# A change to a kernel

A Trainium2 kernel in raw Bass. Each change is traced through the code before it is run; then its result is given, and at the end why.

## The inputs

From the reference program:

~~~python
D_MODEL = 1024
BATCH = 1
SEQ = 256
DEPTH = 1
D_MIX = D_MODEL
D_ATT = D_MIX // 2
ATT_HEAD_DIM = 64
ATT_HEADS = D_ATT // ATT_HEAD_DIM
D_MLSTM = D_MIX - D_ATT
MLSTM_HEADS = 4
MLSTM_HEAD_DIM = D_MLSTM // MLSTM_HEADS
IN_WIDTH = 3 * D_ATT + 4 * D_MLSTM + 2 * MLSTM_HEADS
MOBA_BLOCK = 256
MOBA_TOPK = 3
MOBA_Q_CHUNK = 32
ROPE_THETA = 10000.0
MLSTM_CHUNK = 128
CONV_WIDTH = 4
N_GROUPS = 4
EXPERTS_PER_GROUP = 8
N_EXPERTS = N_GROUPS * EXPERTS_PER_GROUP
TOP_K_EXPERTS = 2
D_EXPERT = 512
MOE_BLOCK_ROWS = 256
NORM_EPS = 1e-6
NEG_INF = -1e30
DEPTH_2 = 2
N_MEM = 256
EPS = 1e-6
SEQ_WIDTH = 2 * D_MODEL
XA_HEADS = 4
XA_HEAD_DIM = D_MODEL // XA_HEADS
XA_WIDTH = XA_HEADS * XA_HEAD_DIM
MIX_WIDTH = SEQ_WIDTH + XA_WIDTH
GLA_HEADS = 4
GLA_DK = (D_MODEL // 2) // GLA_HEADS
GLA_DV = SEQ_WIDTH // GLA_HEADS
GLA_RANK = 16
GLA_TAU = 16.0
GLA_CHUNK = 64
S5_GROUP = 16
S5_GROUPS = SEQ_WIDTH // S5_GROUP
S5_STATE = 64
S5_CHUNK = 128
S5_DT_MIN = 1e-3
S5_DT_MAX = 1e-1
def setup_inputs(seed=0):
    out = dict(first_inputs(seed))
    for name, value in second_inputs(seed + 1).items():
        if name != "x":
            out[name + "_2"] = value
    return out
def setup_inputs(seed=0):
    import zlib
    import numpy as np
    out = dict(_drawn_inputs(seed))
    spreads = {}
    factors = {'norm1_g': 5.428,
     'conv_b': 8.0,
     'attn_out_g': 7.101,
     'mlstm_out_g': 8.0,
     'norm2_g': 3.912,
     'b_rg': 8.0,
     'b_re': 7.808,
     'norm_w_2': 3.109,
     'mem_norm_w_2': 8.0,
     'gla_gate_bias_2': 2.916,
     'gla_out_norm_w_2': 6.811,
     's5_lam_re_2': 200.0,
     's5_b_glu_2': 64.0,
     'final_norm_w_2': 22.489,
     's5_lam_im_2': 25.304,
     's5_log_step_2': 27.68,
     's5_b_re_2': 35.664,
     's5_b_im_2': 35.544,
     's5_c_re_2': 35.08,
     's5_c_im_2': 35.136}
    for name, (base, spread) in spreads.items():
        noise = np.random.default_rng([zlib.crc32(name.encode()), seed]).standard_normal(out[name].shape)
        drawn = base * np.exp(spread * noise) if base else spread * noise
        out[name] = jnp.asarray(drawn.astype(out[name].dtype))
    for name, factor in factors.items():
        out[name] = (out[name] * factor).astype(out[name].dtype)
    return out
~~~

## The kernel

This version passes the check below. Parts that the changes do not touch are left out, as marked.

~~~python
from contextlib import ExitStack
import numpy as np
import concourse.bass as bass
from concourse import mybir
F32 = mybir.dt.float32
F32R = mybir.dt.float32r
BF16 = mybir.dt.bfloat16
I32 = mybir.dt.int32
U32 = mybir.dt.uint32
ALU = mybir.AluOpType
ACT = mybir.ActivationFunctionType
AX = mybir.AxisListType.X
P = 128
# ... lines 14 to 20 left out
RING = 3
TILE = 4096
PI = 3.1415925
TWO_PI = 2.0 * np.pi
# ... lines 25 to 28 left out
FRONT = ("A0", "A2", "A1", "A3", "Q", "K", "V", "U0", "A4", "U1", "A5", "VM", "OM", "A6", "A7", "M0", "A8", "A9",
# ... lines 30 to 32 left out
T_END_FIRST = len(FRONT)
T_GLA = T_END_FIRST + 1
T_GLA_OUT = T_GLA + 14
T_S5 = T_GLA_OUT + 6
# ... lines 37 to 64 left out
class Core:
    def __init__(self, nc, ctx, dram):
        self.nc, self.ctx, self.dram = nc, ctx, dram
        self.ring = self.sb("ring", [P, RING, TILE])
# ... lines 69 to 71 left out
        self.hT = self.sb("hT", [P, KD, TOK])
# ... lines 73 to 79 left out
        self.landed = [self.sem(f"weights_landed_{j}") for j in range(RING)]
        self.tile_done = self.sem("tile_done")
        self.stage_sems = []
    def sb(self, name, shape, dt=F32, ctx=None):
        return (ctx or self.ctx).enter_context(self.nc.sbuf_tensor(name, shape, dt))
    def sem(self, name):
        if self.stage_sems is None:
            return self.ctx.enter_context(self.nc.semaphore(name))
        self.stage_sems.append(self.nc.alloc_semaphore(name))
        return self.stage_sems[-1]
# ... lines 90 to 113 left out
def bc(ap, axis, n):
    ap = ap.unsqueeze(axis)
    shape = list(ap.shape)
    shape[axis] = n
    return ap.broadcast_to(shape)
def stream(k, sp, used_from, used_to):
    n0, n1 = used_from + RING, min(used_to + RING, T_END)
    def load(n, j):
        sp.wait_ge(k.tile_done, n - (RING - 1))
        sp.dma_start(k.ring[:, j, :], k.dram["weights"][n]).then_inc(k.landed[j], 16)
    body = (n1 - n0) // RING
    if body > 1:
        with sp.Fori(0, body) as i:
            for j in range(RING):
                sp.wait_ge(k.tile_done, i * RING + (n0 + j - (RING - 1)))
                sp.dma_start(k.ring[:, (n0 + j) % RING, :],
                             k.dram["weights"][bass.ds(i * RING + (n0 + j), 1)].rearrange("a p n -> (a p) n")
                             ).then_inc(k.landed[(n0 + j) % RING], 16)
        n0 += body * RING
    for n in range(n0, n1):
        load(n, n % RING)
# ... lines 135 to 144 left out
def range_reduce(dve, r, n, ang):
    dve.tensor_scalar(n, ang, 1.0 / TWO_PI, ROUND, ALU.mult, ALU.add)
    dve.drain()
    dve.tensor_scalar(n, n, -ROUND, None, ALU.add)
    dve.drain()
    dve.scalar_tensor_tensor(out=r, in0=n, scalar=-TWO_PI_A, in1=ang, op0=ALU.mult, op1=ALU.add)
    dve.drain()
    dve.scalar_tensor_tensor(out=r, in0=n, scalar=-TWO_PI_B, in1=r, op0=ALU.mult, op1=ALU.add)
    dve.drain()
    dve.scalar_tensor_tensor(out=r, in0=n, scalar=-TWO_PI_C, in1=r, op0=ALU.mult, op1=ALU.add)
    dve.drain()
    return dve.tensor_scalar(r, r, PI, -PI, ALU.min, ALU.max)
def quarter_turn(dve, r, n, angle):
    dve.tensor_scalar(n, angle, PI / 2, -TWO_PI, ALU.is_gt, ALU.mult)
    dve.tensor_scalar(r, angle, float(np.pi / 2), None, ALU.add)
    dve.drain()
    dve.tensor_tensor(r, r, n, ALU.add)
    dve.drain()
    return dve.tensor_scalar(r, r, PI, -PI, ALU.min, ALU.max)
class TwoBanks:
# ... lines 165 to 182 left out
    def full(self, p):
        if self.tile(p) is not None:
            return self.k.tile_done, self.tile(p) + 1
# ... lines 186 to 218 left out
        last = pe.matmul(banks.bank(p)[:, f:f + 1], part[:, f * P:(f + 1) * P], k.c("quarters")[:, 0:1],
                         start=True, stop=True)
# ... lines 221 to 226 left out
def stage_mix(k, a):
    nc, d = k.nc, k.dram
    with ExitStack() as ctx:
        sb = lambda n, s, dt=F32: k.sb(n, s, dt, ctx=ctx)
# ... lines 231 to 245 left out
        ang, red, redc, turns = (r1[:, 1024 + 64 * i:1088 + 64 * i].rearrange("p (t n) -> p t n", t=TT) for i in range(4))
# ... lines 247 to 282 left out
        with nc.Block() as block:
            @block.sync
            def _(sp):
# ... lines 286 to 308 left out
            def _(pe):
# ... lines 310 to 460 left out
            def _(act):
# ... lines 462 to 550 left out
            def _(pool):
                pool.memset(q4[:], 0.0).then_inc(q4_zeroed, 1)
                pool.wait_ge(x_summed, TT)
                rsqrt_mean(k, pool, rstd_x[:], ss_x[:], D).then_inc(x_rstd_ready, 1)
                pool.wait_ge(mem_summed, TT)
                rsqrt_mean(k, pool, rstd_m[:], ss_m[:], D).then_inc(mem_rstd_ready, 1)
                for i, (heads, width) in enumerate(((slice(0, 8), 64), (slice(8, 12), 128))):
                    pool.wait_ge(squares, i + 1)
                    pool.tensor_scalar(hr[:, :, heads], hs[:, :, heads], 1.0 / width, EPS, ALU.mult, ALU.add)
                    pool.drain()
                    for t in range(TT):
                        last = pool.tensor_tensor(out=hr[:, t, heads], in0=hr[:, t, heads],
                                                  in1=k.c("minus_half")[:, heads], op=ALU.pow)
                    last.then_inc(rstd_ready, 1)
            @block.vector
            def _(dve):
# ... lines 567 to 809 left out
def load_expert(k, sp, a, e, j):
    for h in range(2):
        at = slice(h * TILE // 2, (h + 1) * TILE // 2)
        ring = a["ring2"] if e == 0 else k.ring
        sp.dma_start(ring[:, j, at], k.dram["experts"][3 * e + j][:, at]).then_inc(a["expert_landed"][e][j][h], 16)
def stage_route(k, a):
    with ExitStack() as ctx:
        sb = lambda name, s, dt=F32: k.sb(name, s, dt, ctx=ctx)
# ... lines 818 to 836 left out
        with k.nc.Block() as block:
            @block.sync
            def _(sp):
# ... lines 840 to 857 left out
            def _(pe):
# ... lines 859 to 900 left out
            def _(pool):
                pool.memset(a["y"][:], 0.0)
                pool.memset(a["selT"][:], 0.0)
                pool.drain()
                pool.sem_inc(zeroed, 1)
                pool.wait_ge(summed, TT)
                rsqrt_mean(k, pool, rstd[:], ss[:], D).then_inc(rstd_ready, 1)
            @block.scalar
            def _(act):
# ... lines 910 to 932 left out
            def _(dve):
# ... lines 934 to 1020 left out
def stage_experts(k, a):
    S2, HALF = 2 * SLOTS, TILE // 2
    with ExitStack() as ctx:
        sb = lambda name, s, dt=F32: k.sb(name, s, dt, ctx=ctx)
# ... lines 1025 to 1032 left out
        landed, rings = a["expert_landed"], (a["ring2"], k.ring)
# ... lines 1034 to 1042 left out
        with k.nc.Block() as block:
            @block.sync
            def _(sp):
                n_pass = passes(sp)
                def load(b, step, tile):
                    for j in range(3):
                        sp.wait_ge(done, step * 3 + (j + 1 + DONE0))
                        for h in range(2):
                            at = slice(h * HALF, (h + 1) * HALF)
                            sp.dma_start(rings[b][:, j, at], tile(j)[:, at]).then_inc(landed[b][j][h], 16)
# ... lines 1053 to 1065 left out
            def _(pe):
# ... lines 1067 to 1131 left out
            def _(act):
                n_pass = passes(act)
                with act.Fori(0, n_pass) as p:
                    with act.Fori(0, N_EXP // 2) as i:
                        for b in range(2):
                            s = p * N_EXP + i * 2 + b
                            act.wait_ge(done, s * 3 + (2 + DONE0))
                            act.activation(gate[:], h_ps[lower, :], ACT.Silu).then_inc(silu_done, 1)
                            act.wait_ge(selT_done, s + 2)
                            act.copy(selT[:, b, :], selT_ps).then_inc(selT_ready, 1)
                            act.wait_ge(act_turned, s + 1)
                            act.copy(act_t[:], actT_ps).then_inc(act_t_ready, 1)
                            act.wait_ge(done, s * 3 + (3 + DONE0))
                            act.copy(y[:], y_ps).then_inc(y_ready, 1)
            @block.vector
            def _(dve):
# ... lines 1148 to 1176 left out
def stage_first_end(k, a):
    with ExitStack() as ctx:
# ... lines 1179 to 1186 left out
        with k.nc.Block() as block:
            @block.vector
            def _(dve):
# ... lines 1190 to 1209 left out
            def _(act):
                for t in range(TT):
                    for i, (sem, src, junk) in enumerate(((x_ready, k.x, sq), (xg_ready, xg, sq_g))):
                        act.wait_ge(sem, t + 1)
                        act.activation(junk[:, t], src[:, t], ACT.Square, accum_out=ss[:, t, i:i + 1]).then_inc(summed, 1)
                for t in range(TT):
                    act.wait_ge(*((half_done, 1) if t == 0 else (k.tile_done, T_END_FIRST + 1)))
                    act.activation(a["vm"][:, t, 512:1024], k.ps[:, 6 + t, :], ACT.Copy).then_inc(vm_out, 1)
            @block.gpsimd
            def _(pool):
                for t in range(TT):
                    pool.wait_ge(summed, 2 * t + 1)
                    mean, tiny, both, turn_by, keep_by = (stat[:, t, i:i + 1] for i in range(5))
                    pool.tensor_scalar(mean, ss[:, t, 0:1], 1.0 / D, EPS, ALU.mult, ALU.add)
                    pool.drain()
                    pool.tensor_scalar(tiny, mean, EPS, None, ALU.mult)
                    pool.tensor_tensor(out=keep_by, in0=mean, in1=k.c("minus_half")[:, 0:1], op=ALU.pow)
                    pool.wait_ge(summed, 2 * t + 2)
                    pool.tensor_scalar(both, ss[:, t, 1:2], 1.0 / D, None, ALU.mult)
                    pool.drain()
                    pool.tensor_tensor(both, both, tiny, ALU.add)
                    pool.drain()
                    pool.tensor_tensor(out=turn_by, in0=both, in1=k.c("minus_half")[:, 0:1], op=ALU.pow
                                       ).then_inc(rstd_ready, 1)
            @block.tensor
            def _(pe):
                k.wait_tile(pe, T_END_FIRST)
                w = k.slot(T_END_FIRST)
                def memory_half(t, kks):
                    for kk in kks:
                        last = pe.matmul(k.ps[:, 6 + t, :], k.memT[:, kk, t * P:(t + 1) * P], w[:, kk, :],
                                         start=(kk == 0), stop=(kk == KD - 1), skip_group_check=True)
                    return last
                memory_half(0, range(KD)).then_inc(half_done, 1)
                memory_half(1, range(KD // 2))
                for t in range(TT):
                    pe.wait_ge(scaled, t + 1)
                    for f in range(KD):
                        last = pe.transpose(tps[:, t, f // 4, f % 4], xn[:, t, f * P:(f + 1) * P], k.c("ident"))
                        if f % 4 == 3:
                            last.then_inc(turned, 1)
                memory_half(1, range(KD // 2, KD)).then_inc(k.tile_done, 1)
# ... lines 1252 to 1274 left out
class Strassen:
# ... lines 1276 to 1283 left out
    def sum_weights(self, eng, i):
        n = self.first + i
        b11, b12, b21, b22 = self.weights_of(i)
        t1, t2, t4 = self.weight_sums[i % 2]
        eng.wait_ge(self.k.landed[n % RING], 16 * (n // RING + 1))
        if i >= self.fresh:
            eng.wait_ge(self.k.tile_done, n - 1)
# ... lines 1291 to 1295 left out
        eng.tensor_tensor(t4, b21, t2, ALU.subtract).then_inc(self.weights_ready, 1)
    def factors(self, i, rows, row_sums):
# ... lines 1298 to 1300 left out
        t1, t2, t4 = self.weight_sums[i % 2]
# ... lines 1302 to 1312 left out
class GateTiles(Strassen):
    def __init__(self, k, rows, row_sums, weight_sums, ctx):
        super().__init__(k, "glu", T_GLU, weight_sums, 2)
        self.rows, self.row_sums = rows, row_sums
        self.rows_ready, self.bank_done, self.bank_read, self.gate_summed = (
            k.sem(f"glu_{n}") for n in ("rows_ready", "bank_done", "bank_read", "summed"))
# ... lines 1319 to 1326 left out
    def pe_tile(self, pe, i):
# ... lines 1328 to 1332 left out
        for p in self.PRODUCTS:
# ... lines 1334 to 1340 left out
            if p == self.PRODUCTS[-1]:
                last.then_inc(k.tile_done, 1)
# ... lines 1343 to 1362 left out
    def dve_last_bank(self, dve, n):
        c11, c12, _c21, _c22 = self.quarters_of(n)
        dve.wait_ge(self.k.tile_done, self.first + 2 * n + 2)
# ... lines 1366 to 1368 left out
        dve.sem_inc(self.gate_summed, 1)
# ... lines 1370 to 1375 left out
class TokenTiles(Strassen):
    def __init__(self, k, name, first, src, row_sums, weight_sums, quarters, spare):
# ... lines 1378 to 1380 left out
        (self.rows_ready, self.part_done, self.p1_out, self.c11_out, self.u2_out, self.c22_out, self.rest_out) = (
            k.sem(f"{name}_{n}") for n in ("rows_ready", "part_done", "p1_out", "c11_out", "u2_out", "c22_out", "rest_out"))
# ... lines 1383 to 1406 left out
    def pe_second(self, pe, i):
# ... lines 1408 to 1410 left out
        self.pe_products(pe, i, 1, ("p4", "p3"), False).then_inc(self.k.tile_done, 1)
# ... lines 1412 to 1426 left out
    def dve_rest(self, dve, i):
        _c11, c12, c21, _c22 = self.quarters(i)
        dve.wait_ge(self.k.tile_done, self.first + i + 1)
# ... lines 1430 to 1432 left out
class OutProjection(Strassen):
    def __init__(self, k, name, first, zT, bases, row_sums, weight_sums, ctx, fresh=2, sq=None):
# ... lines 1435 to 1437 left out
        self.rows_ready = [k.sem(f"{name}_out_rows_ready_{kb}") for kb in range(3)]
        self.bank_done = k.sem(f"{name}_out_bank_done")
        self.added = k.sem(f"{name}_out_added")
        self.summed = k.sem(f"{name}_out_squared")
# ... lines 1442 to 1445 left out
        self.rstd_ready = k.sem(f"{name}_out_rstd_ready")
# ... lines 1447 to 1459 left out
    def pe_tile(self, pe, i, products=Strassen.PRODUCTS):
# ... lines 1461 to 1466 left out
        for p in products:
# ... lines 1468 to 1472 left out
            if p == self.PRODUCTS[-1]:
                last.then_inc(k.tile_done, 1)
            elif self.ends(i) and p in ("p6", "p7", "p4"):
                last.then_inc(self.bank_done, 1)
    def dve_add(self, dve, n):
        x11, x12, x21, x22 = (self.k.x[:, t, n * 512 + TOK * h:n * 512 + TOK * h + TOK] for t in range(TT) for h in range(2))
        v, add = self.part[:], lambda x, y: dve.tensor_tensor(x, x, y, ALU.add)
# ... lines 1480 to 1498 left out
        dve.wait_ge(self.k.tile_done, self.first + max(i for i in range(6) if self.order[i][0] == n) + 1)
        add(x12, self.sum_of(n, "p3"))
        add(x11, self.sum_of(n, "p2")).then_inc(self.added, 1)
    def act_squares(self, act, n):
        for j, t in enumerate((1, 0)):
            act.wait_ge(self.added, 2 * n + j + 1)
            act.activation(self.sq[:], self.k.x[:, t, n * 512:(n + 1) * 512], ACT.Square,
                           accum_out=self.ss[:, t, n:n + 1]).then_inc(self.summed, 1)
            act.drain()
# ... lines 1508 to 1514 left out
def stage_gla_layer(k, a):
    with ExitStack() as ctx:
        sb = lambda n, s: k.sb(n, s, ctx=ctx)
# ... lines 1518 to 1525 left out
        decay, ss, rstd, junk = sb("decay", [P, 16]), sb("o_ss", [P, 8]), sb("o_rstd", [P, 8]), sb("o_sq", [P, 512])
# ... lines 1527 to 1530 left out
        lr, li, ls, th, red, redc, t1, t2, ar, ai = (sb(f"s5_{x}", [P, 64]) for x in (
# ... lines 1532 to 1537 stand in the diff
        small = pieces(qT[:], P) + pieces(kT[:], P) + pieces(endT[:].rearrange("p h t s -> p (h t) s"), P)
        small += [k.row("gla_bias").rearrange("p (k n) -> p k n", k=4)] + pieces(xqT[:], P)
        large = pieces(state[:], TOK) + pieces(eq[:], TOK) + pieces(qk[:], TOK) + pieces(ek[:], TOK)
        out = OutProjection(k, "gla", T_GLA_OUT, zT, (0, 4), (small[0:3], small[3:6], small[6:9]), (large[0:3], large[3:6]),
# ... lines 1542 to 1545 left out
        tiles = TokenTiles(k, "gla_tm", T_GLA, k.hT, pieces(xqT[:], P),
# ... lines 1547 to 1554 left out
        (low_in, half_done, z_silu, out_dve, out_act, r_done, rT_ready, g_pre, abs_ready, log_ready, g_ready, cum_done, exp_done,
         dec_ready, turned, qkT_ready, att_done, att_ready, upd_done, state_ready, tile_out, o_ready, o_copied, summed,
         rstd_ready, gated, o_turned, z_ready, scored, max_ready, xa_exp_done, p_ready, p_turned, pT_ready,
         xa_out) = (k.sem(n) for n in names)
        lam_in, dt_ready, args_ready, trig_ready, ab_ready, ab_turned, ab_copied, ab_out, s5_scaled, s5_turned = (
            k.sem(x) for x in ("lam_in", "dt_ready", "s5_args_ready", "s5_trig_ready", "s5_ab_ready", "s5_ab_turned",
# ... lines 1561 to 1574 left out
        def wait_half(engine, i):
            if i % 2:
                engine.wait_ge(k.tile_done, T_GLA + i // 2 + 1)
# ... lines 1578 to 1581 left out
        endT_ps = k.ps[:, 4, :].rearrange("p (h t s) -> p h t s", h=4, t=TT)
        cross_ps = k.ps[0:64, 0, :].rearrange("p (i s) -> p i s", i=8)
# ... lines 1584 to 1596 stand in the diff
                    m, h = T_GLA + i // 2, i % 2
                    if h == 0:
# ... lines 1599 to 1604 left out
                    if i < 2:
                        for kk in range(KD):
                            last = pe.matmul(bank, k.hT[:, kk, h * P:(h + 1) * P], w[:, kk, :],
# ... lines 1608 to 1613 left out
                    last.then_inc(k.tile_done if h else half_done, 1)
# ... lines 1615 to 1726 left out
                last.then_inc(xa_out, 1)
# ... lines 1728 to 1732 left out
                pe.wait_ge(ab_ready, 1)
                pe.wait_ge(out.added, 2)
                pe.transpose(k.ps[:, 0, 0:P], ab[:].rearrange("p c n -> p (c n)"), k.c("ident")).then_inc(ab_turned, 1)
# ... lines 1736 to 1744 left out
            def _(act):
# ... lines 1746 to 1763 left out
                act.activation(decay[:], k.ps[:, 0, 0:16], ACT.Exp).then_inc(exp_done, 1)
# ... lines 1765 to 1776 left out
                for i in range(6, TM_END):
                    silu(i)
                    if i < 8:
# ... lines 1780 to 1785 stand in the diff
                for i in range(8):
# ... lines 1787 to 1799 stand in the diff
                act.dma_start(k.dram["s5_ab_rows"].rearrange("c n p -> (c n) p"), ab_T[:]).then_inc(ab_out, 16)
                out.act_squares(act, 1)
            @block.gpsimd
            def _(pool):
                for i in range(1, TM_END):
# ... lines 1805 to 1810 stand in the diff
                def take(i):
# ... lines 1812 to 1820 left out
                dve.tensor_tensor(g, two(0), bc(k.row("gla_bias"), 1, TT), ALU.add)
# ... lines 1822 to 1888 left out
                dve.wait_ge(rstd_ready, 1)
# ... lines 1890 to 1895 stand in the diff
                    dve.wait_ge(z_silu, m + 1)
                    last = dve.tensor_tensor(o, o, z_tm[m], ALU.mult)
# ... lines 1898 to 1903 stand in the diff
                    dve.drain()
# ... lines 1905 to 1912 left out
                dve.reciprocal(rs[:], rs[:])
# ... lines 1914 to 1920 left out
                dve.wait_ge(xa_out, 1)
                z = zT[:, 16:24, :]
                dve.tensor_tensor(z, z, fm(hi), ALU.mult).then_inc(z_ready, 1)
# ... lines 1924 to 1971 stand in the diff
                out.dve_add(dve, 1)
                for j, t in enumerate((1, 0)):
# ... lines 1974 to 1976 left out
                for j, t in enumerate((1, 0)):
                    for b in range(2):
                        dve.wait_ge(s5_turned, 2 * j + b + 1)
                        dve.tensor_tensor(k.hT[:, 4 * b:4 * b + 4, t * P:(t + 1) * P], hT_ps[:, t, b],
                                          bc(gain[:, 4 * b:4 * b + 4], 2, P), ALU.mult)
def stage_s5_scan(k, a):
    with ExitStack() as ctx:
        sb = lambda name, s: k.sb(name, s, ctx=ctx)
# ... lines 1985 to 1999 stand in the diff
        u_of = lambda q: a["uT"][:, q, :].rearrange("p (c e) -> p e c", e=2)
        vr, vi = (k.ps[:, 0:4, c * S:(c + 1) * S] for c in range(2))
# ... lines 2002 to 2009 left out
        with k.nc.Block() as block:
            @block.sync
            def _(sp):
                def load_b(q):
                    sp.dma_start(b_fm[:, q % 2], k.dram["s5_b"][q]).then_inc(b_in[q % 2], 16)
                    for j in range(4):
# ... lines 2016 to 2022 stand in the diff
                    sp.wait_ge(k.tile_done, T_S5 + m - (RING - 1))
                    sp.dma_start(k.ring[:, (T_S5 + m) % RING, :], k.dram["weights"][T_S5 + m]
                                 ).then_inc(k.landed[(T_S5 + m) % RING], 16)
# ... lines 2026 to 2028 left out
                sp.dma_start(own[:], k.dram["pair_diag"]).then_inc(own_in, 16)
# ... lines 2030 to 2032 left out
                load_tile(RING)
                for q in range(N):
# ... lines 2035 to 2063 stand in the diff
                    m, h = T_S5 + i // 2, i % 2
                    if h == 0:
# ... lines 2066 to 2073 left out
                    if i < 28:
                        rhs = k.hT if i < 24 else k.memT
# ... lines 2076 to 2079 left out
                    last.then_inc(k.tile_done if h else half_done, 1)
                def bu(q):
                    pe.wait_ge(b_in[q % 2], 80 * (q // 2 + 1))
                    pe.wait_ge(ab_ready, q + 1)
                    pe.wait_ge(half_out, q // 2 + 1)
                    if q:
                        pe.wait_ge(bu_used, q)
                    for c in range(2):
                        for e, w in enumerate((ab, b_fm[:, q % 2])):
                            for j in range(4):
                                rows = slice(32 * j, 32 * j + 32)
                                last = pe.matmul(k.ps[:, j, c * S:(c + 1) * S], w[rows, c, :], u_of(q)[rows, e, :],
# ... lines 2092 to 2104 stand in the diff
                    pe.wait_ge(skip_ready, q + 1)
# ... lines 2106 to 2115 stand in the diff
                half(1)
                bu(0)
# ... lines 2118 to 2129 stand in the diff
                    b = q % 2
                    if q >= 2:
                        act.wait_ge(table_used, q - 1)
                    for j in range(4):
                        act.activation(sin[b][:, j, :], even, ACT.Copy, scale=a["turns"][:, 4 * q + j:4 * q + j + 1],
                                       bias=ROUND)
                    act.drain()
                    act.activation(sin[b][:], sin[b][:], ACT.Copy, bias=-ROUND).then_inc(n_ready, 1)
                def tables(q):
                    b = q % 2
                    act.wait_ge(frac_ready, q + 1)
                    act.activation(cos[b][:], sin[b][:], ACT.Abs)
                    act.drain()
                    act.activation(sin[b][:], sin[b][:], ACT.Sin, scale=6.2831845)
                    act.activation(cos[b][:], cos[b][:], ACT.Sin, scale=-6.2831845,
                                   bias=a["half_pi"][:]).then_inc(turn_ready, 1)
                def take(i):
                    act.wait_ge(k.tile_done if i % 2 else half_done, T_S5 + i // 2 + 1 if i % 2 else i // 2 + 1)
# ... lines 2148 to 2164 left out
            def _(dve):
                def fraction(q):
                    b = q % 2
                    dve.wait_ge(n_ready, q + 1)
                    for j in range(4):
                        last = dve.scalar_tensor_tensor(out=sin[b][:, j, :], in0=even,
                                                        scalar=a["turns"][:, 4 * q + j:4 * q + j + 1], in1=sin[b][:, j, :],
                                                        op0=ALU.mult, op1=ALU.subtract)
                    last.then_inc(frac_ready, 1)
                def step_in(q):
                    dve.wait_ge(b_in[q % 2], 80 * (q // 2 + 1))
                    b = b_fm[:, q % 2]
                    for c in range(2):
                        dve.tensor_tensor(t_ab[:, c], b, bc(a_fm[:, q % 2, c, :], 1, 2), ALU.mult)
                    dve.drain()
                    dve.tensor_tensor(ab[:, 0, :], t_ab[:, 0, 0, :], t_ab[:, 1, 1, :], ALU.subtract)
                    dve.tensor_tensor(ab[:, 1, :], t_ab[:, 0, 1, :], t_ab[:, 1, 0, :], ALU.add).then_inc(ab_ready, 1)
                def take_y(q):
                    dve.wait_ge(y_done, q + 1)
                    u, out = (x.rearrange("p e c -> p c e") for x in (
# ... lines 2185 to 2198 stand in the diff
                    dve.tensor_tensor(z_im[:], vi, cos[b][:], ALU.mult)
                    dve.tensor_tensor(t_re[:], vi, sin[b][:], ALU.mult)
                    dve.tensor_tensor(t_im[:], vr, sin[b][:], ALU.mult).then_inc(bu_used, 1)
                    if q < N - 1:
# ... lines 2203 to 2206 left out
                    dve.tensor_tensor(z_im[:], z_im[:], t_im[:], ALU.subtract)
                    dve.drain()
                    for j in range(4):
                        d = a["decay"][:, 4 * q + j:4 * q + j + 1].broadcast_to([P, S])
# ... lines 2211 to 2218 stand in the diff
                    dve.tensor_tensor(t_im[:], z_re[:], sin[b][:], ALU.mult)
                    dve.drain()
                    dve.sem_inc(table_used, 1)
# ... lines 2222 to 2227 stand in the diff
def stage_s5_out(k, a, out_dram):
    with ExitStack() as ctx:
        sb = lambda name, s: k.sb(name, s, ctx=ctx)
        sig, p, pT = sb("glu_sig", [P, 2, 4, TOK]), sb("xa1_p", [P, 8, TOK]), sb("xa1_pT", [P, 4, 2, TOK])
        mx, rs = sb("xa1_mx", [P, 8]), sb("xa1_rs", [P, 8])
        rows, rows_in = k.hold_rows(("final_norm",), ctx), k.sem("final_row_in")
        names = ("xa1_scored", "xa1_max_ready", "xa1_exp_done", "xa1_p_ready", "xa1_turned", "xa1_pT_ready", "xa1_out_done",
                 "y_gelu", "z_silu", "sig_ready", "z_ready", "xa1_z_ready", "sig_used", "stored", "normed", "gate_turned")
        (scored, max_ready, exp_done, p_ready, turned, pT_ready, out_done, y_gelu, z_silu, sig_ready, z_ready,
         xa_z_ready, sig_used, stored, normed, gate_turned) = (k.sem(n) for n in names)
# ... lines 2238 to 2251 left out
        with k.nc.Block() as block:
            @block.sync
            def _(sp):
                sp.dma_start(*rows).then_inc(rows_in, 16)
                stream(k, sp, T_GLU, T_END)
                for j, t in enumerate((1, 0)):
                    sp.wait_ge(normed, j + 1)
                    sp.dma_start(out_dram.rearrange("a (t p) d -> p (a t) d", p=P)[:, t, :], k.x[:, t, :]
                                 ).then_inc(stored, 16)
                sp.wait_ge(stored, 16 * TT)
            @block.tensor
            def _(pe):
# ... lines 2264 to 2307 left out
            def _(act):
# ... lines 2309 to 2328 left out
            def _(dve):
# ... lines 2330 to 2357 left out
                def gate(n):
# ... lines 2359 to 2362 left out
                    dve.sem_inc(sig_used, 1)
# ... lines 2364 to 2394 left out
            def _(pool):
                out.pool_rstd(pool)
# ... lines 2397 to 2401 left out
        a["coef"] = k.sb("s5_coef", [P, 4, 16, 2, 4], ctx=ctx)
# ... lines 2403 to 2443 left out
def s5_arrays(g):
# ... lines 2445 to 2448 left out
    b_by_state = np.zeros((16, 2, 64, 2, 4, 2, 16), np.float32)
# ... lines 2450 to 2464 left out
def kernel(**inputs):
# ... lines 2466 to 2491 left out
    weights = np.concatenate(groups, axis=0)
# ... lines 2493 to 2513 left out
    arrays = {
        "weights": weights, "experts": experts, "cols": cols, "rows": rows, **constants(),
# ... lines 2516 to 2523 left out
    fed, dram = {}, {}
# ... lines 2525 to 2530 stand in the diff
    return run_bass_kernel_spmd(nc, [fed], core_ids=[0]).results[0]["out_0"]
~~~

## The check

Each version is built for the chip and then run in the instruction-level simulator with its race detector on. The run must end, and the outputs must be finite and agree with the reference within bounds. A version can fail by a data race, a semaphore race, a deadlock, NaN or inf, wrong values, a read of memory that it has not written, or a refusal by the build. The simulator fills memory that was never written with NaN and refuses most reads of bytes that still belong to an earlier tile. The race detector takes semaphore waits and drains, with what follows from them, as order. Queue order serves between TensorE's matmuls and transposes, except in the row-tile case below; on another engine it does not order a compute instruction's write after an earlier compute instruction's read, whatever the distance. It also counts as data races, when nothing orders them, two engines on one PSUM bank and 32-partition quadrant, reads included; two matmuls from different row tiles of one tiling mode into one bank and quadrant; and two Pool instructions in which different Q7 cores both read or both write the same 16 partitions, the cores being counted from each operand's start partition. A wait on an engine's compute instruction covers its earlier compute instructions. Most reads of SBUF or PSUM bytes last written under another tensor's name are refused, padding included.

## Change 1, to the kernel above

~~~diff
--- before.py
+++ after.py
@@ -1532,6 +1532,11 @@
             "lam_re", "lam_im", "log_step", "th", "red", "redc", "t1", "t2", "ar", "ai"))
         ab, ab_T = sb("s5_ab", [P, 2, 64]), sb("s5_ab_rows_sb", [P, P])
         xn, zT = v[:, :, 0:1024], a["zT"]
+        c_bar, c_tmp = sb("c_bar_out", [P, 4, 2, 2, 4, 32]), sb("c_tmp", [P, 2, 2, 4, 32])
+        c_raw = [x.rearrange("p (q j c g) -> p q j c g", q=y, j=4, c=2) for x, y in (
+            (k.hT[:].rearrange("p f t -> p (f t)"), 8), (v[:, 0, 1024:2048], 4), (v[:, 1, 1024:2048], 4))]
+        raw_of = lambda q: c_raw[0][:, q] if q < 8 else c_raw[q // 4 - 1][:, q % 4]
+        c_in, c_ready, c_out, coef_ready = (k.sem(f"s5_c_{x}") for x in ("in", "ready", "out", "coef_ready"))
         flat = lambda x: x.rearrange("p a n -> p (a n)")
         pieces = lambda x, n: [flat(x)[:, i * 4 * n:(i + 1) * 4 * n].rearrange("p (k n) -> p k n", k=4)
                                for i in range(flat(x).shape[1] // (4 * n))]
@@ -1584,13 +1589,25 @@
         with k.nc.Block() as block:
             @block.sync
             def _(sp):
+                def load(n):
+                    sp.wait_ge(k.tile_done, n - (RING - 1))
+                    sp.dma_start(k.ring[:, n % RING, :], k.dram["weights"][n]).then_inc(k.landed[n % RING], 16)
                 sp.dma_start(w_rank[:], k.dram["w_rank"]).then_inc(low_in, 16)
                 sp.dma_start(w_up[:], k.dram["w_up"]).then_inc(low_in, 16)
                 sp.dma_start(*rows).then_inc(low_in, 16)
                 for dst, name in ((lr, "lam_re_s"), (li, "lam_im_s"), (ls, "log_step_s")):
                     sp.dma_start(dst[:], k.dram[name]).then_inc(lam_in, 16)
-                stream(k, sp, T_END_FIRST, T_S5)
+                stream(k, sp, T_END_FIRST, T_GLA_OUT)
+                for h, q in ((0, 0), (1, 8), (2, 12)):
+                    n = 8 if h == 0 else 4
+                    if h == 1:
+                        load(T_GLA_OUT + RING)
+                        sp.wait_ge(xa_out, 1)
+                    sp.dma_start(c_raw[h], k.dram["s5_c"][q:q + n].rearrange("q p j c g -> p q j c g")).then_inc(c_in, 16)
+                for n in range(T_GLA_OUT + RING + 1, T_S5 + RING):
+                    load(n)
                 sp.wait_ge(ab_out, 16)
+                sp.wait_ge(c_out, 16 * 16)
             @block.tensor
             def _(pe):
                 def half(i):
@@ -1780,6 +1797,12 @@
                         tiles.act_c11(act, i + 2)
                     if i == 6:
                         tiles.act_p1(act, 9)
+                act.wait_ge(lam_in, 48)
+                act.activation(ls[:], ls[:], ACT.Exp).then_inc(dt_ready, 1)
+                act.wait_ge(args_ready, 1)
+                act.activation(a["decay"][:], a["decay"][:], ACT.Exp)
+                act.activation(ai[:], red[:], ACT.Sin)
+                act.activation(ar[:], redc[:], ACT.Sin).then_inc(trig_ready, 1)
                 for i in range(FM, HALVES):
                     take(i)
                 act.wait_ge(max_ready, 1)
@@ -1787,13 +1810,11 @@
                     last = act.activation(p[:, i, :], s_ps[:, i, :], ACT.Exp, bias=mx[:, i:i + 1], scale=1.0 / 16.0,
                                           accum_out=rs[:, i:i + 1])
                 last.then_inc(xa_exp_done, 1)
-                act.wait_ge(lam_in, 48)
-                act.activation(ls[:], ls[:], ACT.Exp).then_inc(dt_ready, 1)
-                act.wait_ge(args_ready, 1)
-                act.activation(a["decay"][:], a["decay"][:], ACT.Exp)
-                act.activation(ai[:], red[:], ACT.Sin)
-                act.activation(ar[:], redc[:], ACT.Sin).then_inc(trig_ready, 1)
-                out.act_squares(act, 0)
+                for q in range(16):
+                    if q == 10:
+                        out.act_squares(act, 0)
+                    act.wait_ge(c_ready, q + 1)
+                    act.dma_start(k.dram["s5_c_bar"][q], c_bar[:, q % 4].rearrange("p c e j g -> p (c e j g)")).then_inc(c_out, 16)
                 act.wait_ge(ab_turned, 1)
                 act.activation(ab_T[:], k.ps[:, 0, 0:P], ACT.Copy).then_inc(ab_copied, 1)
                 act.wait_ge(ab_copied, 1)
@@ -1805,6 +1826,21 @@
                     tiles.sum_weights(pool, i)
                 pool.wait_ge(summed, 8)
                 rsqrt_mean(k, pool, rstd[:], ss[:], 512).then_inc(rstd_ready, 1)
+                pool.wait_ge(coef_ready, 1)
+                for q in range(16):
+                    pool.wait_ge(c_in, 16 if q < 8 else 48)
+                    b = q % 4
+                    if q >= 4:
+                        pool.wait_ge(c_out, 16 * (q - 3))
+                    c_re, c_im = (bc(raw_of(q)[:, :, c, :], 1, 2) for c in range(2))
+                    cr, neg_cr, neg_ci = (bc(a["coef"][:, i, q], 3, 32) for i in (0, 2, 3))
+                    pool.tensor_tensor(c_bar[:, b, 0], c_re, cr, ALU.mult)
+                    pool.tensor_tensor(c_bar[:, b, 1], c_re, neg_ci, ALU.mult)
+                    pool.tensor_tensor(c_tmp[:, 0], c_im, neg_ci, ALU.mult)
+                    pool.tensor_tensor(c_tmp[:, 1], c_im, neg_cr, ALU.mult)
+                    pool.drain()
+                    pool.tensor_tensor(c_bar[:, b], c_bar[:, b], c_tmp[:], ALU.add).then_inc(c_ready, 1)
+                    pool.drain()
                 out.pool_rstd(pool)
             @block.vector
             def _(dve):
@@ -1890,6 +1926,14 @@
                 normalise(0)
                 tiles.dve_rest(dve, 9)
                 normalise(1)
+                dve.wait_ge(dt_ready, 1)
+                dve.tensor_tensor(a["decay"][:], lr[:], ls[:], ALU.mult)
+                dve.tensor_tensor(th[:], li[:], ls[:], ALU.mult)
+                dve.drain()
+                range_reduce(dve, red[:], t1[:], th[:])
+                dve.drain()
+                dve.tensor_scalar(a["turns"][:], red[:], 1.0 / TWO_PI, None, ALU.mult)
+                quarter_turn(dve, redc[:], t1[:], red[:]).then_inc(args_ready, 1)
                 dve.drain()
                 for m in range(4):
                     o = v[:, :, m * 512:(m + 1) * 512]
@@ -1898,6 +1942,40 @@
                     if m % 2:
                         last.then_inc(gated, 1)
                 dve.drain()
+                dve.wait_ge(trig_ready, 1)
+                dve.tensor_tensor(ab[:, 0, :], ar[:], a["decay"][:], ALU.mult)
+                dve.tensor_tensor(ab[:, 1, :], ai[:], a["decay"][:], ALU.mult)
+                dve.tensor_tensor(t1[:], lr[:], lr[:], ALU.mult)
+                dve.tensor_tensor(t2[:], li[:], li[:], ALU.mult)
+                dve.drain()
+                dve.sem_inc(ab_ready, 1)
+                dve.tensor_tensor(a["decay"][:], a["decay"][:], a["decay"][:], ALU.mult)
+                dve.tensor_scalar(ar[:], ab[:, 0, :], -1.0, None, ALU.add)
+                dve.tensor_tensor(t1[:], t1[:], t2[:], ALU.add)
+                dve.drain()
+                dve.reciprocal(t1[:], t1[:])
+                dve.tensor_tensor(th[:], ar[:], lr[:], ALU.mult)
+                dve.tensor_tensor(red[:], ab[:, 1, :], li[:], ALU.mult)
+                dve.tensor_tensor(redc[:], ab[:, 1, :], lr[:], ALU.mult)
+                dve.tensor_tensor(t2[:], ar[:], li[:], ALU.mult)
+                dve.drain()
+                dve.tensor_tensor(th[:], th[:], red[:], ALU.add)
+                dve.tensor_tensor(redc[:], redc[:], t2[:], ALU.subtract)
+                dve.drain()
+                pairs = lambda x: x.rearrange("p (q j) -> p q j", j=4)
+                coef_re, coef_im = a["coef"][:, 0], a["coef"][:, 1]
+                dve.tensor_tensor(coef_re[:, :, 0, :], pairs(th[:]), pairs(t1[:]), ALU.mult)
+                dve.tensor_tensor(coef_im[:, :, 0, :], pairs(redc[:]), pairs(t1[:]), ALU.mult)
+                dve.drain()
+                dve.tensor_tensor(pairs(th[:]), coef_re[:, :, 0, :], pairs(ab[:, 0, :]), ALU.mult)
+                dve.tensor_tensor(pairs(t2[:]), coef_im[:, :, 0, :], pairs(ab[:, 1, :]), ALU.mult)
+                dve.tensor_tensor(pairs(red[:]), coef_re[:, :, 0, :], pairs(ab[:, 1, :]), ALU.mult)
+                dve.tensor_tensor(pairs(redc[:]), coef_im[:, :, 0, :], pairs(ab[:, 0, :]), ALU.mult)
+                dve.drain()
+                dve.tensor_tensor(coef_re[:, :, 1, :], pairs(th[:]), pairs(t2[:]), ALU.subtract)
+                dve.tensor_tensor(coef_im[:, :, 1, :], pairs(red[:]), pairs(redc[:]), ALU.add)
+                dve.drain()
+                dve.tensor_scalar(a["coef"][:, 2:4], a["coef"][:, 0:2], -1.0, None, ALU.mult).then_inc(coef_ready, 1)
                 for r in range(2):
                     dve.wait_ge(o_turned, KD * (r + 1))
                     dve.tensor_copy(zT[:, 8 * r:8 * r + 8, :], fm(lo)).then_inc(z_ready, 1)
@@ -1924,48 +2002,6 @@
                 dve.drain()
                 out.dve_rows(dve, 2)
                 out.sum_weights(dve, 3)
-                dve.wait_ge(dt_ready, 1)
-                dve.tensor_tensor(a["decay"][:], lr[:], ls[:], ALU.mult)
-                dve.tensor_tensor(th[:], li[:], ls[:], ALU.mult)
-                dve.drain()
-                range_reduce(dve, red[:], t1[:], th[:])
-                dve.drain()
-                dve.tensor_scalar(a["turns"][:], red[:], 1.0 / TWO_PI, None, ALU.mult)
-                quarter_turn(dve, redc[:], t1[:], red[:]).then_inc(args_ready, 1)
-                dve.wait_ge(trig_ready, 1)
-                dve.tensor_tensor(ab[:, 0, :], ar[:], a["decay"][:], ALU.mult)
-                dve.tensor_tensor(ab[:, 1, :], ai[:], a["decay"][:], ALU.mult)
-                dve.tensor_tensor(t1[:], lr[:], lr[:], ALU.mult)
-                dve.tensor_tensor(t2[:], li[:], li[:], ALU.mult)
-                dve.drain()
-                dve.sem_inc(ab_ready, 1)
-                dve.tensor_tensor(a["decay"][:], a["decay"][:], a["decay"][:], ALU.mult)
-                dve.tensor_scalar(ar[:], ab[:, 0, :], -1.0, None, ALU.add)
-                dve.tensor_tensor(t1[:], t1[:], t2[:], ALU.add)
-                dve.drain()
-                dve.reciprocal(t1[:], t1[:])
-                dve.tensor_tensor(th[:], ar[:], lr[:], ALU.mult)
-                dve.tensor_tensor(red[:], ab[:, 1, :], li[:], ALU.mult)
-                dve.tensor_tensor(redc[:], ab[:, 1, :], lr[:], ALU.mult)
-                dve.tensor_tensor(t2[:], ar[:], li[:], ALU.mult)
-                dve.drain()
-                dve.tensor_tensor(th[:], th[:], red[:], ALU.add)
-                dve.tensor_tensor(redc[:], redc[:], t2[:], ALU.subtract)
-                dve.drain()
-                pairs = lambda x: x.rearrange("p (q j) -> p q j", j=4)
-                coef_re, coef_im = a["coef"][:, 0], a["coef"][:, 1]
-                dve.tensor_tensor(coef_re[:, :, 0, :], pairs(th[:]), pairs(t1[:]), ALU.mult)
-                dve.tensor_tensor(coef_im[:, :, 0, :], pairs(redc[:]), pairs(t1[:]), ALU.mult)
-                dve.drain()
-                dve.tensor_tensor(pairs(th[:]), coef_re[:, :, 0, :], pairs(ab[:, 0, :]), ALU.mult)
-                dve.tensor_tensor(pairs(t2[:]), coef_im[:, :, 0, :], pairs(ab[:, 1, :]), ALU.mult)
-                dve.tensor_tensor(pairs(red[:]), coef_re[:, :, 0, :], pairs(ab[:, 1, :]), ALU.mult)
-                dve.tensor_tensor(pairs(redc[:]), coef_im[:, :, 0, :], pairs(ab[:, 0, :]), ALU.mult)
-                dve.drain()
-                dve.tensor_tensor(coef_re[:, :, 1, :], pairs(th[:]), pairs(t2[:]), ALU.subtract)
-                dve.tensor_tensor(coef_im[:, :, 1, :], pairs(red[:]), pairs(redc[:]), ALU.add)
-                dve.drain()
-                dve.tensor_scalar(a["coef"][:, 2:4], a["coef"][:, 0:2], -1.0, None, ALU.mult)
                 out.dve_add(dve, 0)
                 out.sum_weights(dve, 4)
                 out.sum_weights(dve, 5)
@@ -1985,15 +2021,16 @@
         S = TOK // 2
         b_fm, b_sm, a_fm = sb("b_raw", [P, 2, 2, P]), sb("b_by_state", [P, 2, 2, P]), sb("s5_a_rows", [P, 2, 2, P])
         ab, t_ab = sb("ab_bar", [P, 2, P]), sb("ab_tmp", [P, 2, 2, P])
-        craw, cb, ct = sb("c_raw", [P, 2, 4, 2, 32]), sb("c_bar", [P, 2, 2, 2, 4, 32]), sb("c_tmp", [P, 2, 2, 4, 32])
+        cb = sb("c_bar", [P, 3, 2, 2, 4, 32])
         skip, own = sb("skip", [P, P]), sb("pair_diag", [P, P])
         sin, cos = ([sb(f"s5_{x}{i}", [P, 4, S]) for i in range(2)] for x in ("sin", "cos"))
         z_re, z_im, t_re, t_im = (sb(f"s5_{x}", [P, 4, S]) for x in ("z_re", "z_im", "t_re", "t_im"))
-        x_re, x_im = (sb(f"s5_{x}", [P, 4, S + 1]) for x in ("x_re", "x_im"))
-        b_in, c_in, bs_in = ([k.sem(f"s5_{x}_in_{i}") for i in range(2)] for x in ("b", "c", "b_by_state"))
-        names = ("own_in", "c_bar_ready", "ab_bar_ready", "bu_done", "bu_used", "n_ready", "frac_ready", "turn_ready",
+        x_re, x_im = (sb(f"s5_{x}", [P, 2, 4, S + 1]) for x in ("x_re", "x_im"))
+        b_in, bs_in = ([k.sem(f"s5_{x}_in_{i}") for i in range(2)] for x in ("b", "b_by_state"))
+        cb_in = [k.sem(f"s5_c_bar_in_{i}") for i in range(3)]
+        names = ("own_in", "ab_bar_ready", "bu_done", "bu_used", "n_ready", "frac_ready", "turn_ready",
                  "table_used", "rotated", "skip_done", "skip_ready", "y_done", "y_out", "first_half_done", "half_out")
-        (own_in, cb_ready, ab_ready, bu_done, bu_used, n_ready, frac_ready, turn_ready, table_used, rotated, skip_done,
+        (own_in, ab_ready, bu_done, bu_used, n_ready, frac_ready, turn_ready, table_used, rotated, skip_done,
          skip_ready, y_done, y_out, half_done, half_out) = (k.sem(f"s5_{x}") for x in names)
         N = 16
         even = k.c("iota256").rearrange("p (c e) -> p e c", e=2)[:, 0, :]
@@ -2016,7 +2053,7 @@
                         sp.dma_start(a_fm[32 * j:32 * j + 32, q % 2], k.dram["s5_ab_rows"][:, 4 * q + j, :]
                                      .partition_broadcast(32)).then_inc(b_in[q % 2], 16)
                 def load_c(q):
-                    sp.dma_start(craw[:, q % 2], k.dram["s5_c"][q]).then_inc(c_in[q % 2], 16)
+                    sp.dma_start(cb[:, q % 3].rearrange("p c e j g -> p (c e j g)"), k.dram["s5_c_bar"][q]).then_inc(cb_in[q % 3], 16)
                 def load_bs(q):
                     sp.dma_start(b_sm[:, q % 2], k.dram["s5_b_by_state"][q]).then_inc(bs_in[q % 2], 16)
                 def load_tile(m):
@@ -2035,29 +2072,14 @@
                     if q + 2 < N:
                         sp.wait_ge(bu_done, q + 1)
                         load_b(q + 2)
-                        sp.wait_ge(cb_ready, q + 1)
+                        if q:
+                            sp.wait_ge(y_done, q)
                         load_c(q + 2)
                         sp.wait_ge(skip_done, q + 1)
                         load_bs(q + 2)
                     for i in halves_of[q]:
                         if i % 2:
                             load_tile(i // 2 + RING)
-            @block.gpsimd
-            def _(pool):
-                for q in range(N):
-                    b = q % 2
-                    pool.wait_ge(c_in[b], 16 * (q // 2 + 1))
-                    if q >= 2:
-                        pool.wait_ge(y_done, q - 1)
-                    c_re, c_im = (bc(craw[:, b, :, c, :], 1, 2) for c in range(2))
-                    cr, neg_cr, neg_ci = (bc(a["coef"][:, i, q], 3, 32) for i in (0, 2, 3))
-                    pool.tensor_tensor(cb[:, b, 0], c_re, cr, ALU.mult)
-                    pool.tensor_tensor(cb[:, b, 1], c_re, neg_ci, ALU.mult)
-                    pool.tensor_tensor(ct[:, 0], c_im, neg_ci, ALU.mult)
-                    pool.tensor_tensor(ct[:, 1], c_im, neg_cr, ALU.mult)
-                    pool.drain()
-                    pool.tensor_tensor(cb[:, b], cb[:, b], ct[:], ALU.add).then_inc(cb_ready, 1)
-                    pool.drain()
             @block.tensor
             def _(pe):
                 def half(i):
@@ -2092,13 +2114,13 @@
                                                  start=(e == 0), stop=(e == 1), skip_group_check=True)
                     last.then_inc(bu_done, 1)
                 def skip_product(q):
-                    pe.wait_ge(cb_ready, q + 1)
+                    pe.wait_ge(cb_in[q % 3], 16 * (q // 3 + 1))
                     pe.wait_ge(bs_in[q % 2], 16 * (q // 2 + 1))
                     if q >= 2:
                         pe.wait_ge(y_out, q - 1)
                     for c in range(2):
                         last = pe.matmul(k.ps[:, 4 + q % 2, 2 * S:3 * S], b_sm[:, q % 2, c, :],
-                                         cb[:, q % 2, c, 0].rearrange("p j g -> p (j g)"), start=(c == 0), stop=(c == 1),
+                                         cb[:, q % 3, c, 0].rearrange("p j g -> p (j g)"), start=(c == 0), stop=(c == 1),
                                          skip_group_check=True)
                     last.then_inc(skip_done, 1)
                 def y(q):
@@ -2106,10 +2128,10 @@
                     pe.wait_ge(rotated, q + 1)
                     out = k.ps[:, 4 + q % 2, :]
                     pe.matmul(out[:, 0:S], skip[:], u_of(q)[:, 0, :], start=True, stop=False, skip_group_check=True)
-                    for c, x in enumerate((x_re, x_im)):
+                    for c, x in enumerate((x_re[:, q % 2], x_im[:, q % 2])):
                         for e in range(2):
                             for j in range(4):
-                                last = pe.matmul(out[32 * j:32 * j + 32, e * S:(e + 1) * S], cb[:, q % 2, c, 1 - e, j, :],
+                                last = pe.matmul(out[32 * j:32 * j + 32, e * S:(e + 1) * S], cb[:, q % 3, c, 1 - e, j, :],
                                                  x[:, j, e:e + S], start=False, stop=(c == 1), skip_group_check=True)
                     last.then_inc(y_done, 1)
                 half(0)
@@ -2118,12 +2140,14 @@
                 for q in range(N):
                     now = halves_of[q]
                     half(now[0])
+                    if q:
+                        y(q - 1)
                     if q < N - 1:
                         bu(q + 1)
                     skip_product(q)
                     for i in now[1:]:
                         half(i)
-                    y(q)
+                y(N - 1)
             @block.scalar
             def _(act):
                 def numbers(q):
@@ -2185,14 +2209,14 @@
                         u_of(q), k.ps[:, 4 + q % 2, 0:TOK].rearrange("p (e c) -> p e c", e=2)))
                     dve.scalar_tensor_tensor(out=u, in0=u, in1=out, scalar=k.col("s5_d", q),
                                              op0=ALU.mult, op1=ALU.add).then_inc(y_out, 1)
-                dve.memset(x_re[:, :, 0:1], 0.0)
-                dve.memset(x_im[:, :, 0:1], 0.0)
+                dve.memset(x_re[:, :, :, 0:1], 0.0)
+                dve.memset(x_im[:, :, :, 0:1], 0.0)
                 fraction(0)
                 step_in(0)
                 dve.wait_ge(own_in, 16)
                 for q in range(N):
                     b = q % 2
-                    e_re, e_im = x_re[:, :, 1:], x_im[:, :, 1:]
+                    e_re, e_im = x_re[:, b, :, 1:], x_im[:, b, :, 1:]
                     dve.wait_ge(turn_ready, q + 1)
                     dve.wait_ge(bu_done, q + 1)
                     dve.tensor_tensor(z_re[:], vr, cos[b][:], ALU.mult)
@@ -2211,8 +2235,6 @@
                         dve.tensor_tensor_scan(z_re[:, j, :], d, z_re[:, j, :], 0.0, ALU.mult, ALU.add)
                         dve.tensor_tensor_scan(z_im[:, j, :], d, z_im[:, j, :], 0.0, ALU.mult, ALU.add)
                     dve.drain()
-                    if q:
-                        take_y(q - 1)
                     dve.tensor_tensor(e_re, z_re[:], cos[b][:], ALU.mult)
                     dve.tensor_tensor(e_im, z_im[:], cos[b][:], ALU.mult)
                     dve.tensor_tensor(t_re[:], z_im[:], sin[b][:], ALU.mult)
@@ -2222,6 +2244,8 @@
                     dve.tensor_tensor(e_re, e_re, t_re[:], ALU.subtract)
                     dve.tensor_tensor(e_im, e_im, t_im[:], ALU.add).then_inc(rotated, 1)
                     dve.wait_ge(skip_done, q + 1)
+                    if q:
+                        take_y(q - 1)
                     dve.tensor_tensor(skip[:], k.ps[:, 4 + b, 2 * S:3 * S], own[:], ALU.mult).then_inc(skip_ready, 1)
                     dve.drain()
                 take_y(N - 1)
@@ -2525,6 +2549,7 @@
     for name, value in arrays.items():
         fed[f"in_{name}"] = np.ascontiguousarray(value)
         dram[name] = nc.dram_tensor(f"in_{name}", value.shape, mybir.dt.from_np(value.dtype), kind="ExternalInput").ap()
+    dram["s5_c_bar"] = nc.dram_tensor("s5_c_bar", (16, P, 512), F32).ap()
     dram["s5_ab_rows"] = nc.dram_tensor("s5_ab_rows", (2, 64, P), F32).ap()
     out = nc.dram_tensor("out_0", (1, TOK, D), F32, kind="ExternalOutput").ap()
     build(nc, dram, out)
~~~

### Trace

1. Hunks in the diff's order.
- stage_gla_layer buffers: adds `c_bar` [P,4,2,2,4,32] (8 KiB per partition) and `c_tmp` (2 KiB). `c_raw` views lie over `k.hT` and over `v[:, 0/1, 1024:2048]`. New semaphores: `c_in`, `c_ready`, `c_out`, `coef_ready`.
- sync: stream stops at `T_GLA_OUT`, then come three `s5_c` loads on `c_in`, the remaining tiles, and a wait on `c_out` 256.
- scalar: the S5 transcendentals move earlier. A 16-trip DMA loop from `c_bar` is added, with `act_squares(act, 0)` at q = 10.
- gpsimd: 16 trips of the C product.
- vector: the lambda arithmetic moves earlier and ends in `coef_ready`.
- stage_s5_scan: `cb` has 3 slots loaded from DRAM on `cb_in[3]`, the Pool block is removed, `x_re`/`x_im` are double, `y(q-1)` and `take_y(q-1)` move.
- kernel: DRAM tensor `s5_c_bar`, (16, P, 512).

2. Shapes. Eight raw groups are 8*4*2*32 = 2048 elements, equal to KD*TOK = 8*256 in `hT`. Four groups are 1024, equal to each upper half of `v`. One `c_bar` slot is 2*2*4*32 = 512 floats, the DRAM row. The Pool operands are all SBUF, so they are legal there. The two stages grow by 10 KiB and about 2 KiB; the total cannot be formed from the printed lines.

3. May the first raw load overwrite `hT` too early? The last trip of `stream(k, sp, T_END_FIRST, T_GLA_OUT)` is n = T_GLA_OUT + 2, which waits `tile_done` >= T_GLA_OUT. All fourteen GLA tiles are then complete, so their `hT` reads are finished. At the other end DVE rewrites `hT` after the norm, whose `out.pool_rstd(pool)` follows the sixteen products. That overlay is closed at both ends.

4. The `v` overlays wait `xa_out` 1. Reads of those halves by the o transposes precede it if PE issues them before the attention product; those PE lines are left out. DVE waits `o_turned` before `xa_out`, which agrees with that order but does not prove it.

5. Moved vector and scalar work. DVE raises `args_ready`; ACT then computes exp and sin, raising `trig_ready`; DVE waits it before reusing `red`, `redc` and `decay`. `dt_ready` precedes the `decay` product. `coef_ready` is attached to the last coefficient write, and the earlier writes were drained. ACT reaches its `args_ready` wait after the token-tile work that precedes DVE's `normalise(1)`, so no cycle is visible.

6. Can the new loops deadlock? Pool q = 4 needs `c_out` 16, which ACT's DMA 0 supplies after `c_ready` 1. Pool q = 8 needs `c_in` 48, supplied once `xa_out` passes. ACT at q = 10 waits on DVE's block 0 additions, which need no C product in the printed lines. Sync loads tile T_GLA_OUT + 3 before waiting `xa_out`. No printed cycle is found.

7. Which increments can meet `pool.wait_ge(c_in, 16 if q < 8 else 48)`? Three DMAs add 16 each to the same `c_in`. Sync issues load 0 with no wait for its completion, then after `xa_out` issues load 1 and load 2. `xa_out` says nothing about load 0's landing, nor about whether Pool has passed its waits of 16. Pool repeats that wait at q = 0 through 7. With loads 0 and 1 both in flight, a count of 16 can be, say, 10 from load 0 and 6 from load 1. The Trainium skill's DMA page states that two DMAs in flight on one semaphore can satisfy the earlier threshold by the later one's partial completions, and prescribes a semaphore per in-flight slot. The intended first-load wait is therefore ambiguous.

8. The same question for `c_out`, in numbers. Pool fills slots 0, 1, 2, 3 with no `c_out` wait, raising `c_ready` to 4. ACT issues DMAs 0 to 3 as each becomes ready; for these its loop waits only for `c_ready`, never for a DMA. Pool at q = 4 executes `pool.wait_ge(c_out, 16 * (q - 3))`, threshold 16, and then writes slot 0. Up to four transfers are pending on one `c_out`. Pieces of DMAs 0 to 3 can supply the 16 while DMA 0 still reads slot 0.

9. Does ACT's queue order repair this? The same DMA page says completion is not FIFO per issuing engine, so the shared queue does not. At q = 8 the threshold is 80, and DMAs 4 to 7 may be issued; at q = 15 it is 192 and any outstanding transfers still mix. Only the final 16*16 wait counts a complete set. The consequence of a wrong release would be a write racing a DMA read, but the root condition is a wait that different increments can meet.

10. stage_s5_scan. `load_c(q+2)` reuses slot (q-1)%3 after `y_done` q, which covers `y(q-1)`; each `cb_in` slot therefore has one transfer outstanding, unlike `c_out`. PE's wait is 16 for q = 0 to 2, 32 for q = 3, and 96 for q = 15.

11. Delayed y. PE `y(q-1)` waits `skip_ready` q and `rotated` q; DVE in trip q waits `y_done` q before overwriting `skip`. `skip_product(q)` waits `y_out` q-1, so its bank 4+q%2 has been evacuated by `take_y(q-2)`. The `x` slot rewritten at q was last read by `y(q-2)`, whose completion DVE awaited in trip q-1. At q = 15 the final `y(15)` meets `take_y(15)`. These dependencies hold without the removed Pool waits.

12. Forecast: the arithmetic, shapes and delayed scan appear consistent, while `c_in` and then `c_out` let several unordered DMAs meet an intermediate threshold. The structure exists on every schedule, and the `c_in` wait comes first. A semaphore race should be reported ahead of any damaged slot.

Verdict before the run: it fails with a semaphore race (chance of passing: 8 in 100).

### Result

The version failed with a semaphore race.

~~~text
SemaphoreRace: Pool (I-3497) waits for semaphore $106 s5_c_out >= 16, which can be met by Activation (I-3339) (incremented it to 16) and also by Activation (I-3345) (incremented it to 64): on hardware the wait may pass after either.
~~~

## Trying a fix

Step 8 found it: Pool's q = 4 wait for `s5_c_out` >= 16 is met by Activation's first transfer (to 16) or another in flight (to 64). A repair can count each slot's transfers alone; step 7's `c_in` mixing can be removed by a split too.

~~~diff
--- before.py
+++ after.py
@@ -1537,5 +1537,7 @@
             (k.hT[:].rearrange("p f t -> p (f t)"), 8), (v[:, 0, 1024:2048], 4), (v[:, 1, 1024:2048], 4))]
         raw_of = lambda q: c_raw[0][:, q] if q < 8 else c_raw[q // 4 - 1][:, q % 4]
-        c_in, c_ready, c_out, coef_ready = (k.sem(f"s5_c_{x}") for x in ("in", "ready", "out", "coef_ready"))
+        c_ready, coef_ready = (k.sem(f"s5_c_{x}") for x in ("ready", "coef_ready"))
+        c_in = [k.sem(f"s5_c_raw_in_{i}") for i in range(2)]
+        c_out = [k.sem(f"s5_c_out_{i}") for i in range(4)]
         flat = lambda x: x.rearrange("p a n -> p (a n)")
         pieces = lambda x, n: [flat(x)[:, i * 4 * n:(i + 1) * 4 * n].rearrange("p (k n) -> p k n", k=4)
@@ -1604,9 +1606,11 @@
                         load(T_GLA_OUT + RING)
                         sp.wait_ge(xa_out, 1)
-                    sp.dma_start(c_raw[h], k.dram["s5_c"][q:q + n].rearrange("q p j c g -> p q j c g")).then_inc(c_in, 16)
+                    sp.dma_start(c_raw[h], k.dram["s5_c"][q:q + n].rearrange("q p j c g -> p q j c g")
+                                 ).then_inc(c_in[min(h, 1)], 16)
                 for n in range(T_GLA_OUT + RING + 1, T_S5 + RING):
                     load(n)
                 sp.wait_ge(ab_out, 16)
-                sp.wait_ge(c_out, 16 * 16)
+                for b in range(4):
+                    sp.wait_ge(c_out[b], 16 * 4)
             @block.tensor
             def _(pe):
@@ -1815,5 +1819,6 @@
                         out.act_squares(act, 0)
                     act.wait_ge(c_ready, q + 1)
-                    act.dma_start(k.dram["s5_c_bar"][q], c_bar[:, q % 4].rearrange("p c e j g -> p (c e j g)")).then_inc(c_out, 16)
+                    act.dma_start(k.dram["s5_c_bar"][q], c_bar[:, q % 4].rearrange("p c e j g -> p (c e j g)")
+                                  ).then_inc(c_out[q % 4], 16)
                 act.wait_ge(ab_turned, 1)
                 act.activation(ab_T[:], k.ps[:, 0, 0:P], ACT.Copy).then_inc(ab_copied, 1)
@@ -1829,8 +1834,8 @@
                 pool.wait_ge(coef_ready, 1)
                 for q in range(16):
-                    pool.wait_ge(c_in, 16 if q < 8 else 48)
+                    pool.wait_ge(c_in[q // 8], 16 * (q // 8 + 1))
                     b = q % 4
                     if q >= 4:
-                        pool.wait_ge(c_out, 16 * (q - 3))
+                        pool.wait_ge(c_out[b], 16 * (q // 4))
                     c_re, c_im = (bc(raw_of(q)[:, :, c, :], 1, 2) for c in range(2))
                     cr, neg_cr, neg_ci = (bc(a["coef"][:, i, q], 3, 32) for i in (0, 2, 3))
~~~

Each `c_out` semaphore has one transfer in flight: its next DMA follows `c_ready`, hence Pool's wait for the previous one. Thresholds are 16, 32, 48 and finally 64 four times. Load 0 has its own semaphore; loads 1 and 2 are awaited together at 32. Four more semaphores should fit. The main risk is a second fault that the first hid: the `v` overlays after `xa_out` rest on left-out readers, as does the space total. Chance of passing: 80 in 100.

The patched version passed the check.

The pass confirms that nothing else in the version stops this check; the patched version was not run on a chip. The patch cures the fault and gives up no overlap of the change. Loads 1 and 2 share `c_in[1]`, but Pool waits for their full 32, so neither can stand in for the other. The `c_in` split was not tested alone. The forecast's reserve about the `v` overlays rests on left-out readers, as it says.

## Why change 1 failed

The rule is on the Trainium skill's DMA page: transfers in flight on one semaphore can meet a threshold meant for the earlier one, and completion is not FIFO per issuing engine.

Before the change Pool's products went straight to PE, under `y_done`, and each raw slot had its own `c_in[q % 2]`, reloaded only after `cb_ready`.

A chip could be harmed too: Pool could overwrite slot 0 while store 0 still reads it, corrupting `s5_c_bar` (not run).

The trace in hindsight. The trace's verdict was right. Step 8 decided it, and step 9's thresholds 80 and 192 recount correctly.

Step 12 ranks `c_in` ahead of `c_out`. Its words "the `c_in` wait comes first" are true of Pool's program order, but as a forecast of the report the ranking missed: the message names `s5_c_out`.

Step 7's `c_in` fault stands by the code and the DMA page; no message settles it. The patched version removes it: load 0 has a semaphore alone, and the other two are awaited as a whole.

Step 4 rested on left-out PE lines, and steps 5 and 6 partly on unseen lines. The patched version keeps those overlays and loops, and its pass shows no fault there in the simulator only.

To carry over. When several DMAs raise one semaphore and a wait asks for fewer than all of them, check whether the increments that the wait does not count are ordered after that wait, or after the increments that it does count. Issue from one engine gives neither order. One semaphore per slot removes the mixing if the slot's next DMA follows a wait for its last one; with a shared semaphore and a wait that asks for fewer than all of its DMAs, the later DMA must itself be held back until that wait has passed or the earlier DMAs have landed.
